# A change to a kernel

A Trainium2 kernel in Tile. Each change is traced through the code before it is run; then its result is given, and at the end why.

## The inputs

From the reference program:

~~~python
D_MODEL = 1024
BATCH = 1
SEQ = 1024
DEPTH = 1
CHUNK = 64
Q_BLOCK = 128
SB_HEAD_DIM = 64
SB_HEADS = D_MODEL // 128
SB_WIDTH = SB_HEADS * SB_HEAD_DIM
SSM_WIDTH = D_MODEL // 2
SSM_GROUP = 16
SSM_GROUPS = SSM_WIDTH // SSM_GROUP
SSM_STATE = 64
N_MEM = 256
XA_HEADS = 4
XA_HEAD_DIM = D_MODEL // XA_HEADS
D_FF = 11 * D_MODEL // 4
CONV_WIDTH = 3
RMS_EPS = 1e-6
IN_WIDTH = 3 * SB_WIDTH + SSM_WIDTH + 2 * D_MODEL
kernel_name = "hybrid_stickbreak_s5_memxattn_convffn"
_drawn_inputs = setup_inputs
def setup_inputs(seed: int = 0) -> dict:
    key = jax.random.key(seed)
    ks = jax.random.split(key, 32)
    L, D, G, P, C = DEPTH, D_MODEL, SSM_GROUPS, SSM_STATE, SSM_GROUP
    gain = lambda k: 1.0 + _normal(k, (L, D), 0.05)
    return {
        "x": _normal(ks[0], (BATCH, SEQ, D), 1.0),
        "mem": _normal(ks[1], (BATCH, N_MEM, D), 1.0),
        "norm_mix_pre": gain(ks[2]),
        "norm_mix_post": gain(ks[3]),
        "w_in": _normal(ks[4], (L, D, IN_WIDTH), D ** -0.5),
        "b_gate": _normal(ks[5], (L, 2 * D), 0.01),
        "ssm_a_re": -0.5 + _normal(ks[6], (L, G, P), 0.01),
        "ssm_a_im": jnp.pi * jnp.arange(P, dtype=jnp.float32)[None, None, :] + _normal(ks[7], (L, G, P), 0.01),
        "ssm_log_dt": jax.random.uniform(ks[8], (L, G), jnp.float32, math.log(1e-3), math.log(1e-1)),
        "ssm_b_re": _normal(ks[9], (L, G, P, C), (2 * C) ** -0.5),
        "ssm_b_im": _normal(ks[10], (L, G, P, C), (2 * C) ** -0.5),
        "ssm_c_re": _normal(ks[11], (L, G, C, P), (2 * P) ** -0.5),
        "ssm_c_im": _normal(ks[12], (L, G, C, P), (2 * P) ** -0.5),
        "ssm_d": _normal(ks[13], (L, SSM_WIDTH), 1.0),
        "ssm_w_glu": _normal(ks[14], (L, SSM_WIDTH, SSM_WIDTH), SSM_WIDTH ** -0.5),
        "ssm_b_glu": _normal(ks[15], (L, SSM_WIDTH), 0.01),
        "w_branch_attn": _normal(ks[16], (L, SB_WIDTH, D), SB_WIDTH ** -0.5),
        "w_branch_ssm": _normal(ks[17], (L, SSM_WIDTH, D), SSM_WIDTH ** -0.5),
        "w_out": _normal(ks[18], (L, D, D), D ** -0.5),
        "norm_xa_pre": gain(ks[19]),
        "norm_xa_post": gain(ks[20]),
        "norm_mem": gain(ks[21]),
        "xa_wq": _normal(ks[22], (L, D, D), D ** -0.5),
        "xa_wk": _normal(ks[23], (L, D, D), D ** -0.5),
        "xa_wv": _normal(ks[24], (L, D, D), D ** -0.5),
        "xa_wo": _normal(ks[25], (L, D, D), D ** -0.5),
        "norm_ffn_pre": gain(ks[26]),
        "norm_ffn_post": gain(ks[27]),
        "ffn_w_up": _normal(ks[28], (L, D, 2 * D_FF), D ** -0.5),
        "ffn_conv_w": _normal(ks[29], (L, CONV_WIDTH, 2 * D_FF), CONV_WIDTH ** -0.5),
        "ffn_conv_b": _normal(ks[30], (L, 2 * D_FF), 0.01),
        "ffn_w_down": _normal(ks[31], (L, D_FF, D), D_FF ** -0.5),
    }
def setup_inputs(seed=0):
    import zlib
    import numpy as np
    out = dict(_drawn_inputs(seed))
    spreads = {}
    factors = {'b_gate': 8.0,
     'ssm_a_re': 64.0,
     'ssm_b_re': 3.708,
     'ssm_b_im': 3.676,
     'ssm_c_re': 3.647,
     'ssm_c_im': 3.682,
     'ssm_b_glu': 33.472,
     'ffn_conv_b': 7.978}
    for name, (base, spread) in spreads.items():
        noise = np.random.default_rng([zlib.crc32(name.encode()), seed]).standard_normal(out[name].shape)
        drawn = base * np.exp(spread * noise) if base else spread * noise
        out[name] = __import__('jax').numpy.asarray(drawn.astype(out[name].dtype))
    for name, factor in factors.items():
        out[name] = (out[name] * factor).astype(out[name].dtype)
    return out
~~~

## The kernel

This version passes the check below. Parts that the changes do not touch are left out, as marked.

~~~python
import heapq
import itertools
import math
from contextlib import ExitStack, contextmanager
import concourse.bass as bass
import concourse.tile as tile
from concourse import mybir
from concourse.masks import make_identity
from concourse._compat import with_exitstack
F32 = mybir.dt.float32
F32R = mybir.dt.float32r
BF16 = mybir.dt.bfloat16
# ... lines 13 to 21 left out
NF = 22
# ... lines 23 to 38 left out
def kernel_body(ctx: ExitStack, tc: tile.TileContext, a: dict, out: bass.AP, dbg=None):
# ... lines 40 to 42 left out
    const = ctx.enter_context(tc.tile_pool(name="const", bufs=1, side="left"))
    wpool = ctx.enter_context(tc.tile_pool(name="wpool", bufs=6, side="left"))
    dpool = ctx.enter_context(tc.tile_pool(name="dpool", bufs=1, space=DRAM))
    ha = ctx.enter_context(tc.tile_pool(name="ha", bufs=4, side="left"))
# ... lines 47 to 55 left out
    sd = [dpool.tile([7, P, 512], F32, name=f"sd{q}") for q in range(NF // 2)]
    td = [dpool.tile([4, P, 512], F32, name=f"td{q}") for q in range(NF // 2)]
# ... lines 58 to 74 left out
    pr_ = wr.enter_context(tc.tile_pool(name="pr", bufs=1, side="left"))
# ... lines 76 to 111 left out
        ws = wpool.tile([P, 1024], F32, tag="ws", name="ws", bufs=WS)
# ... lines 113 to 137 left out
    def projN_steps(acc, chunks, stat, lo=None, order=None, have=None):
        have = {} if have is None else have
        order = order or range(len(chunks))
        for c in order:
# ... lines 142 to 144 left out
            for k2 in range(2):
                k = 2 * c + k2
                for i in range(len(acc)):
                    sh, sl = stat(i, k)
                    mm3(acc[i], sh, sl, wh[:, k2 * 512:(k2 + 1) * 512], wl[:, k2 * 512:(k2 + 1) * 512],
                        c == order[0] and k2 == 0, c == order[-1] and k2 == 1)
# ... lines 151 to 158 left out
        def __call__(self, slots=1):
# ... lines 160 to 184 left out
    by_time.enter_context(tc.manual_schedule(engines={mybir.EngineType.PE, mybir.EngineType.Activation,
                                                      mybir.EngineType.DVE, mybir.EngineType.Pool}))
# ... lines 187 to 204 left out
            self.ws = wpool.tile([P, 1024], F32, tag="ws", name="ws", bufs=WS)
# ... lines 206 to 272 left out
    px = wx.enter_context(tc.tile_pool(name="px", bufs=1, side="left"))
    rf, ra = ExitStack(), ExitStack()
    rf.enter_context(banks(f=(512, 2)))
    ra.enter_context(banks(keep="f", m=(512, 6)))
    pa = ra.enter_context(tc.tile_pool(name="pa", bufs=1, side="right"))
    r0 = ExitStack()
    p0 = r0.enter_context(tc.tile_pool(name="p0", bufs=1, side="right", reuse_waits="tile"))
    rp = ExitStack()
    pq = rp.enter_context(tc.tile_pool(name="pq", bufs=1, side="right", reuse_waits="tile"))
# ... lines 282 to 371 left out
        at(t_, lambda _, go=go, args=args: go(*args))
# ... lines 373 to 384 left out
        line(t_, (lambda t=t: square(t), 1.6), (lambda t=t: rate(t), 0))
# ... lines 386 to 505 left out
    line(u_begin + 6.5, (lambda: in_out(1), 1.0), (rp.close, 0))
    tabs, wof, fof, eof, uof, rof, ttof = {}, {}, {}, {}, {}, {}, {}
    sh4 = [P, 4, 8, 16]
    def open_t():
        r0.close()
        open_t.pool = rt.enter_context(tc.tile_pool(name="pt", bufs=1, side="right", reuse_waits="tile"))
# ... lines 512 to 665 left out
    def open_b():
        nonlocal Tt
        wx.close()
        pb.append(rs.enter_context(tc.tile_pool(name="pb", bufs=1, side="left", reuse_waits="tile")))
        open_b.pool = rt.enter_context(tc.tile_pool(name="pt2", bufs=1, side="right", reuse_waits="tile"))
# ... lines 671 to 733 left out
    def open_g():
        rt.close()
        open_g.pool = rg.enter_context(tc.tile_pool(name="pg", bufs=1, side="right", reuse_waits="tile"))
# ... lines 737 to 745 left out
        at(t0, lambda _, i=i: y_high(i))
# ... lines 747 to 774 left out
    rs.close()
    rg.close()
    ra.close()
    rb = ExitStack()
    rb.enter_context(banks(keep="f", z=(512, 2), w=(512, 2), o=(512, 2)))
    rqk = ExitStack()
    pqk = rqk.enter_context(tc.tile_pool(name="pqk", bufs=2, side="right", reuse_waits="tile"))
    rat = ExitStack()
    pat = rat.enter_context(tc.tile_pool(name="pat", bufs=2, side="right", reuse_waits="tile"))
# ... lines 784 to 904 left out
    held = groups.pop()
    for g, (_, go, args, took) in enumerate(groups):
        fill((22, 25, 28, 31)[g] if g < 4 else 38 + round((len(fills) - 38) * (g - 4) / (len(groups) - 4)))
        at(t, lambda t, go=go, args=args: go(t, *args))
# ... lines 909 to 969 left out
            self.raw = self.raw() if self.raw else wpool.tile([P, 1024], F32, tag="ws", name="ws", bufs=WS)
# ... lines 971 to 983 left out
    def open_c():
        rat.close()
        pool_of["c"] = rc_.enter_context(tc.tile_pool(name="pc", bufs=2, side="right", reuse_waits="tile"))
# ... lines 987 to 1101 left out
    def open_5():
        nonlocal hb
        rc_.close()
        rqk.close()
        wr.close()
        hb = ctx.enter_context(tc.tile_pool(name="hb", bufs=4, side="left", reuse_waits="tile"))
        pool_of["5"] = p5 = r5.enter_context(tc.tile_pool(name="p5", bufs=1, side="right", reuse_waits="tile"))
# ... lines 1109 to 1240 left out
    by_time.close()
    r5.close()
    rb.close()
    rf.close()
    mk, mv = mem_kv
    rps = ExitStack()
    rps.enter_context(banks(m=(512, 4), a=(512, 4)))
# ... lines 1248 to 1259 left out
    p6 = r6.enter_context(tc.tile_pool(name="p6", bufs=1, side="right", reuse_waits="tile"))
# ... lines 1261 to 1263 left out
    p6a = r6a.enter_context(tc.tile_pool(name="p6a", bufs=1, side="right", reuse_waits="tile"))
# ... lines 1265 to 1274 left out
        ws = wpool.tile([P, 1024], F32, tag="ws", name="ws", bufs=WS)
# ... lines 1276 to 1382 left out
    by_hand = ctx.enter_context(ExitStack())
    by_hand.enter_context(tc.manual_schedule(engines={mybir.EngineType.PE}))
# ... lines 1385 to 1398 left out
    r6a.close()
    rps.close()
    rps.enter_context(banks(t=(512, 2), p=(512, 6)))
    p6b = r6.enter_context(tc.tile_pool(name="p6b", bufs=1, side="right", reuse_waits="tile"))
# ... lines 1403 to 1474 left out
    class Pair:
# ... lines 1476 to 1479 left out
            self.wg = wpool.tile([P, 1024], F32, tag="ws", name="wg", bufs=WS)
            dma(self.wg, a["ffn_up_T"][self.p])
        def load_at(self, n, dst):
            setattr(self, n, dst)
            dma(dst, a["ffn_up_T"][self.p + (NF if n == "wv" else 0)])
        def load_v(self):
            self.wv = p7.tile([P, 1024], F32, tag="wv", name="wv")
            dma(self.wv, a["ffn_up_T"][NF + self.p])
        def add(self, name, x, y):
            self.t[name] = t = p7.tile([P, 512], F32, tag="tt", name="t" + name, bufs=4)
            V.tensor_tensor(t, x, y, op=ALU.subtract)
            return t
        def load_first(self, n):
            w = p6b.tile([P, 1024], F32, name=n) if n == "wv" else wpool.tile([P, 1024], F32, tag="ws", name=n, bufs=WS)
            setattr(self, n, w)
            dma(w, a["ffn_up_T"][self.p + (NF if n == "wv" else 0)])
# ... lines 1496 to 1510 left out
        def operand(self, prod):
            bm = wpool.tile([P, 2, 512], F32R, tag="w", name="bm")
            lo_, hi_ = slice(0, 512), slice(512, 1024)
            if prod in (1, 2, 3):
                w, sl, n = {1: (self.wg, lo_, self.p), 2: (self.wg, hi_, self.p), 3: (self.wv, hi_, NF + self.p)}[prod]
# ... lines 1516 to 1539 left out
    order = []
    for p in range(1, NF):
        order += [(p, 1), (p - 1, 4), (p, 5), (p, 6), (p, 2), (p, 7), (p, 3)]
    order[-7:] = [(NF - 1, 1), (NF - 2, 4)] + [(NF - 1, n) for n in (6, 5, 7, 2, 4, 3)]
    pairs = [Pair(p) for p in range(NF)]
    ops, accs, todo = {}, {}, iter(order)
# ... lines 1546 to 1553 left out
    FULL = slice(0, 512)
    PART = slice(0, 384), slice(384, 512)
    def product(p, prod, cols=FULL):
        bm = ops[p, prod]
        pieces = [(quad[LEFT[prod]], cols, cols)]
        if prod == 3 and cols == PART[0]:
            pieces = [(quad["S4a"], slice(0, 256), slice(0, 256)), (quad["S4"], slice(256, 384), slice(256, 384))]
        if prod in (1, 2, 5) and cols.start == 0:
            accs[p, prod] = ps("p")
        whole = accs[p, {1: 1, 6: 1, 7: 1, 4: 1, 2: 2, 5: 5, 3: 5}[prod]]
        alone = prod in (1, 2, 5) or (p, prod) == (0, 4)
        for q, to, cs in pieces:
            for k in range(4):
                ks, acc = slice(k * P, (k + 1) * P), whole[:, to]
                T.matmul(acc, bm[:, 0, ks], q[:, 0, k, cs], start=alone and k == 0, stop=False, skip_group_check=True)
                T.matmul(acc, bm[:, 0, ks], q[:, 1, k, cs], start=False, stop=False, skip_group_check=True)
                T.matmul(acc, bm[:, 1, ks], q[:, 0, k, cs], start=False, stop=k == 3, skip_group_check=True)
        right, b = {1: (0, 0), 2: (0, 0), 3: (1, 0), 6: (1, 0), 5: (1, 1), 7: (1, 1), 4: (0, 1)}[prod]
        first = p == 0 and prod != 4
        def part(x):
            return x[:, cols.start // P:cols.stop // P]
        src = whole[:, cols].rearrange("p (c t) -> p c t", t=P)
        if (p, prod) == (0, 4):
            V.tensor_tensor(block(0, 0, 1), src, block(1, 1, 1), op=ALU.add)
        elif prod in (5, 6, 4) or prod == (2 if p == 0 else 1):
            C.copy(part(block(p, right, b)), src)
        elif first:
            C.copy(part(block(1, right, b)), src)
        else:
            dst = block(p, right, b)
            V.tensor_tensor(dst, src, dst, op=ALU.add)
    BACK, ON = (1, 1, 2, 3, 0), (0, 0, 1, 2, 3)
    pairs[0].load_first("wv")
    st = unit(3, "p", (BACK, ON))
    pump(st, 5)
    both(2)
    pump(st, 9)
    drain(turn(2, 0))
    pump(st, 4)
    drain(turn(2, 1))
    pump(st, 3)
    pairs[0].load_first("wg")
    pairs[1].load_g()
    pairs[0].first_sums()
    pump(st, 4)
    drain(pairs[0].first(1, 2))
    pump(st, 4)
    lows = {n: pairs[0].first(n) for n in (5, 3, 6, 7)}
    pump(lows[5])
    pump(lows[3])
    go = ([p6.tile([P, D], F32, tag="xn", name="xr", bufs=2) for _ in range(2)],
          [p6.tile([P, 2], F32, tag="ss", name="ss", bufs=4) for _ in range(2)], [])
    for i in range(2):
        dma(go[0][i], x1_d[6 + i])
    drain(st)
    uu = hb.tile([P, 4, S], F32, tag="hb", name="uu")
    tail = ExitStack()
    tail.enter_context(tc.manual_schedule(engines={mybir.EngineType.Activation, mybir.EngineType.DVE}))
    xr3, ss3, r3 = go
    unit_out(3, 0, gain=False)
    unit_out(3, 1, gain=False)
    drain(lows[5])
    pump(lows[6])
    o3 = rows_rate(3)
    unit_out(3, 0, square=False)
    unit_out(3, 1, square=False)
    drain(lows[6])
    for i in range(2):
        V.scalar_tensor_tensor(yu[3][i], yu[3][i], o3[:, i:i + 1], xr3[i], op0=ALU.mult, op1=ALU.add)
    def rate3(i):
        C.activation(xr3[i], yu[3][i], AF.Square, accum_out=ss3[i][:, 0:1])
        r3.append(rstd_of(p6, ss3[i]))
    def norm3(i):
        V.scalar_tensor_tensor(xr3[i], yu[3][i], r3[i], gfp, op0=ALU.mult, op1=ALU.mult)
        xn_of[3, i] = xr3[i]
    product(0, 1, PART[0])
    product(0, 2, PART[0])
    rate3(0)
    drain(lows[3])
    norm3(0)
    rate3(1)
    for i in range(2):
        C.dma_start(x2_d[6 + i], yu[3][i])
    product(0, 5, PART[0])
    pump(lows[7])
    drain(lows[7])
    norm3(1)
    product(0, 6, PART[0])
    product(0, 3, PART[0])
    drain(turn(3, 0))
    st = turn(3, 1)
    pump(st, 2)
    product(0, 7, PART[0])
    product(0, 2, PART[1])
    pump(st)
    product(0, 1, PART[1])
    pump(st)
    product(0, 5, PART[1])
    product(0, 6, PART[1])
    drain(st)
    product(0, 3, PART[1])
    for j in range(2):
        dma(f(quad["S4"][:, j, :, 0:256]), f(quad["S4a"][:, j]))
    product(0, 7, PART[1])
# ... lines 1658 to 1663 stand in the diff
    wv12 = p7.tile([P, 2, D], F32, tag="dr", name="wv12")
    pairs[1].load_at("wv", wv12[:, 0])
    pairs[2].load_at("wv", wv12[:, 1])
    cw = p7.tile([P, 4, 2 * NF], F32, name="cw")
    dma(cw, a["ffn_conv"])
    for n in range(LEAD):
        prep()
        if n == 1:
            pairs[2].load_g()
    conv = {}
    g_of = {}
    dr, st_ = {}, {}
    def c_scale(p, right):
        n = NF * right + p
        if right:
            c = p7.tile([P, S], F32, tag="cv", name="cv")
        else:
            c = p7.tile([P, S], F32, tag="cg", name="cg", bufs=3)
        conv[p, right] = c
        C.activation(c, place(p, right), AF.Identity, bias=cw[:, 3, n:n + 1], scale=cw[:, 2, n:n + 1])
    def c_tap(p, right, lag):
        n, c, u = NF * right + p, conv[p, right], place(p, right)
        V.scalar_tensor_tensor(c[:, lag:], u[:, :S - lag], cw[:, 2 - lag, n:n + 1], c[:, lag:],
                               op0=ALU.mult, op1=ALU.add)
    def c_gelu(p):
        C.activation(conv[p, 0], conv[p, 0], AF.Gelu_apprx_tanh)
    def c_mul(p):
        g_of[p] = g = conv.pop((p, 0))
        V.tensor_tensor(g, g, conv.pop((p, 1)), op=ALU.mult)
    def keep(dst, x, y, op):
        t = p7.tile([P, 512], F32, tag="st", name="st", bufs=5)
        V.tensor_tensor(t, x, y, op=op)
        dma(dst, t)
        return t
    def down_left(q, part):
        g0, g1 = g_of[2 * q], g_of[2 * q + 1]
        h0, h1 = slice(0, 512), slice(512, S)
        if part == 0:
            dma(sd[q][1], g1[:, h0])
            dma(sd[q][0], g0[:, h0])
            st_[q] = keep(sd[q][4], g0[:, h1], g1[:, h1], ALU.add)
            keep(sd[q][6], g0[:, h0], g0[:, h1], ALU.subtract)
            dma(sd[q][3], g1[:, h1])
        else:
            s2 = keep(sd[q][5], st_.pop(q), g0[:, h0], ALU.subtract)
            keep(sd[q][2], g1[:, h0], s2, ALU.subtract)
            g_of.pop(2 * q), g_of.pop(2 * q + 1)
    def down_load(q):
        dr[q] = p7.tile([P, 2, D], F32, tag="dr", name="dr")
        for j in range(2):
            dma(dr[q][:, j], a["ffn_down"][2 * q + j])
    def down_right(q, part):
        b = dr[q]
        h0, h1 = slice(0, 512), slice(512, D)
        if part == 0:
            st_["d", q] = keep(td[q][0], b[:, 0, h1], b[:, 0, h0], ALU.subtract)
            keep(td[q][2], b[:, 1, h1], b[:, 0, h1], ALU.subtract)
        else:
            t2 = keep(td[q][1], b[:, 1, h1], st_.pop(("d", q)), ALU.subtract)
            keep(td[q][3], b[:, 1, h0], t2, ALU.subtract)
            dr.pop(q)
    def chores(w, r):
        p, m = w - 1, w - 2
        live, done = 0 <= p < NF, 0 <= m < NF
        q = m // 2
        if m == 0 and r in (4, 6):
            down_right(0, r // 2 - 2)
        if r == (0 if m else 1) and done:
            c_mul(m)
        slot = r - 2 if p == 0 else r
        one = int(p < NF - 1)
        if live and slot == 0:
            c_scale(p, one)
        elif live and slot == 1:
            c_tap(p, one, 1)
        elif live and slot == 2:
            c_tap(p, one, 2)
            c_scale(p, 1 - one)
        elif live and slot == 3:
            c_tap(p, 1 - one, 1)
        elif live and slot == 4:
            c_tap(p, 1 - one, 2)
        if live and p and slot == 5:
            c_gelu(p)
        if (w, r) == (2, 0):
            c_gelu(0)
        if r == 0 and m > 0 and done:
            (down_left if m % 2 else down_right)(q, 0)
        elif r == 4 and m > 0 and done:
            (down_left if m % 2 else down_right)(q, 1)
            if m % 2 and q + 1 < NF // 2:
                down_load(q + 1)
    ring = []
    steps2 = [(prod, q) for prod in (2, 1, 5, 6, 3, 7, 4) for q in range(NF // 2)]
    raws, view = [], []
    def load2():
        prod, q = steps2[len(raws)]
        n = len(raws)
        raw = (p7.tile([P, 2, 512], F32, tag="wv", name="raw") if n == 2 else
               wpool.tile([P, 2, 512], F32, tag="ws" if n < 2 else "w", name="raw", bufs=WS if n < 2 else 6))
        raws.append(raw)
        h0, h1 = slice(0, 512), slice(512, D)
        dma(raw[:, 0], sd[q][prod - 1])
        dma(raw[:, 1], {1: a["ffn_down"][2 * q][:, h0], 2: a["ffn_down"][2 * q + 1][:, h0],
                        3: a["ffn_down"][2 * q + 1][:, h1], 4: td[q][3], 5: td[q][0], 6: td[q][1], 7: td[q][2]}[prod])
    def ring_add():
        if len(ring) < 6:
            pool, tag = ((hb, "hb"), (ha, "ha"))[len(ring) in (2, 3, 5)]
            ring.append(pool.tile([P, 2, 2, 2, 512], F32R, tag=tag, name="dn"))
    def prep2():
        n = len(view)
        if n // 2 == len(ring):
            ring_add()
        v = ring[(n // 2) % 6][:, n % 2]
        view.append(v)
        split(v[:, 0], v[:, 1], raws[n])
        raws[n] = None
    def ahead(i):
        for _ in range(2):
            if len(raws) < min(len(steps2), i + AHEAD + 4, 10 if i < 4 else 999):
                load2()
        for _ in range(2):
            if len(view) < min(len(raws), i + AHEAD + 1):
                prep2()
    last = len(order) - 1
    for s in range(last + 1):
        prep()
        w, r = 1 + s // 7, s % 7
        if r == 4 and w + 2 < NF:
            pairs[w + 2].load_g()
        if r == 2 and 2 < w + 1 < NF:
# ... lines 1795 to 1800 stand in the diff
            continue
        if s == last - 4:
            seam = ExitStack()
            seam.enter_context(tc.manual_schedule(engines={mybir.EngineType.Activation}))
        product(*order[s])
        chores(w, r)
        for _ in range(3 if s == last - 4 else 1):
            load2()
        if s in (last - 2, last - 1):
            prep2()
    rps.close()
    rps.enter_context(banks(d=(512, 8)))
    bank_b = [ps("d") for _ in range(4)]
    bank_a = [ps("d") for _ in range(4)]
    for _ in range(6):
        ring_add()
    y = [ha.tile([P, 4, D], F32, tag="ha", name="y0"), None]
    h0, h1 = slice(0, 512), slice(512, D)
    def mm_step(acc, v, tiles, first, last):
        for i in tiles:
            sl = slice(i * P, (i + 1) * P)
            T.matmul(acc[i], v[:, 0, 0, sl], v[:, 0, 1], start=first, stop=False, skip_group_check=True)
            T.matmul(acc[i], v[:, 0, 0, sl], v[:, 1, 1], start=False, stop=False, skip_group_check=True)
            T.matmul(acc[i], v[:, 1, 0, sl], v[:, 0, 1], start=False, stop=last, skip_group_check=True)
    def out_row(i, t, ss, two, gain=lambda: None):
        xt = p8.tile([P, D], F32, tag="x2t", name="x2t", bufs=3)
        dma(xt, x2_d[t])
        rr = rstd_of(p8, ss, two=two)
        gain()
        yt = y[t // 4][:, i]
        for sl in ((slice(0, D),) if t < KT - 1 else (h0, h1)):
            V.scalar_tensor_tensor(yt[:, sl], yt[:, sl], rr, xt[:, sl], op0=ALU.mult, op1=ALU.add)
            dma(out[t * P:(t + 1) * P, sl], yt[:, sl])
    def sums():
        return p8.tile([P, 2], F32, tag="ss", name="ss", bufs=6)
    def tail0():
        for i in range(4):
            ss = sums()
            jk = p8.tile([P, D], F32, tag="jk", name="jk", bufs=2)
            C.activation(jk, y[0][:, i], AF.Square, accum_out=ss[:, 0:1])
            V.tensor_tensor(y[0][:, i], y[0][:, i], gfo, op=ALU.mult)
            yield
            out_row(i, i, ss, False)
            yield
    i2, t0 = 0, None
    for prod in (2, 1, 5, 6, 3, 7):
        acc = bank_b if prod in (2, 5, 3) else bank_a
        for k in range(NF // 2):
            ahead(i2)
            if i2 == 0:
                chores(NF, 1)
                chores(NF, 2)
            elif i2 == 1:
                chores(NF, 3)
            elif i2 == 2:
                chores(NF, 4)
                chores(NF, 5)
            elif i2 == 3:
                chores(NF + 1, 0)
            elif i2 == 4:
                chores(NF + 1, 4)
                seam.close()
                r7.close()
                r8 = ExitStack()
                p8 = r8.enter_context(tc.tile_pool(name="p8", bufs=1, side="right", reuse_waits="tile"))
                gfo = gain_row(p8, "g_ffn_post")
                y[1] = hb.tile([P, 4, D], F32, tag="hb", name="y1")
            if t0 is not None and k % 2:
                pump(t0, 2)
            mm_step(acc, view[i2], range(4), prod in (2, 1, 5) and k == 0, k == NF // 2 - 1)
            view[i2] = None
            i2 += 1
        for i in range(4):
            if prod == 2:
                C.copy(y[0][:, i, h0], acc[i])
            elif prod == 5:
                C.copy(y[1][:, i, h1], acc[i])
            elif prod == 6:
                C.copy(y[0][:, i, h1], acc[i])
            else:
# ... lines 1881 to 1886 left out
    for i in range(4):
        for k in range(NF // 2):
# ... lines 1889 to 1895 left out
            mm_step(bank_a, view[i2 + k], (i,), False, k == NF // 2 - 1)
# ... lines 1897 to 1900 left out
    r8.close()
    rps.close()
# ... lines 1903 to 1908 left out
def layout(i):
# ... lines 1910 to 1924 left out
    are, aim = i["ssm_a_re"].T, i["ssm_a_im"].T
# ... lines 1926 to 1942 left out
    o["ffn_conv"] = cwb.reshape(4, 2 * NF, P).transpose(2, 0, 1)
    o["ffn_down"] = i["ffn_w_down"].reshape(NF, P, D)
# ... lines 1945 to 1958 left out
~~~

## The check

Each version is built for the chip and then run in the instruction-level simulator with its race detector on. The run must end, and the outputs must be finite and agree with the reference within bounds. A version can fail by a data race, a semaphore race, a deadlock, NaN or inf, wrong values, a read of memory that it has not written, or a refusal by the build. The simulator fills memory that was never written with NaN and refuses most reads of bytes that still belong to an earlier tile. Tile gives a tile its slot at its first write; tiles of one tag take their slots in the order in which the code first writes them, while other ready work may be reordered; a deadlock over slots is found when the kernel is built. The race detector takes semaphore waits and drains, with what follows from them, as order. Queue order serves between TensorE's matmuls and transposes, except in the row-tile case below; on another engine it does not order a compute instruction's write after an earlier compute instruction's read, whatever the distance. It also counts as data races, when nothing orders them, two engines on one PSUM bank and 32-partition quadrant, reads included; two matmuls from different row tiles of one tiling mode into one bank and quadrant; and two Pool instructions in which different Q7 cores both read or both write the same 16 partitions, the cores being counted from each operand's start partition. A wait on an engine's compute instruction covers its earlier compute instructions. Most reads of SBUF or PSUM bytes last written under another tensor's name are refused, padding included.

## Change 1, to the kernel above

~~~diff
--- before.py
+++ after.py
@@ -1658,6 +1658,7 @@
     for right, b in ((0, 0), (1, 0), (1, 1)):
         V.tensor_tensor(block(0, right, b), block(0, right, b), block(1, right, b), op=ALU.add)
     tail.close()
+    tail.enter_context(tc.manual_schedule(engines={mybir.EngineType.Activation}))
     r6.close()
     r7 = ExitStack()
     p7 = r7.enter_context(tc.tile_pool(name="p7", bufs=1, side="right", reuse_waits="tile"))
@@ -1795,6 +1796,12 @@
             pairs[w + 1].load_v()
         if s == 9:
             down_load(0)
+        if s < 9:
+            product(*order[s])
+            chores(w, r)
+            continue
+        if s == 9:
+            tail.close()
         if s < last - 4:
             chores(w, r)
             product(*order[s])
~~~

### Trace

1. The diff by hunk.
 - Hunk 1: after `tail.close()`, `tail` is re-entered with a manual schedule on Activation alone, before `r6.close()` and the opening of `p7`.
 - Hunk 2: for s = 0..8 the body becomes `product(*order[s])` then `chores(w, r)` then `continue`, instead of chores first. At s = 9 `tail.close()` ends the manual region. It touches the blocks written by products, PSUM tag "p", and p7 tags "cv", "cg" and "dr".

2. Is reusing `tail` legal Python? An `ExitStack` may be entered again after `close()`, and s reaches 9 because `last` is far above it. The region therefore spans p7's opening, the `prep()` calls, and trips 0 to 8.

3. Does the swap change values? With `w, r = 1 + s // 7, s % 7`, the order is (1,1), (0,4), (1,5), (1,6), (1,2), (1,7), (1,3), then (2,1), (1,4).
 - s = 1: (0,4) writes `block(0, 0, 1)`; chores has slot = r - 2 = -1, so no conv work.
 - s = 2: (1,5) copies to `block(1, 1, 1)`; chores runs `c_scale(0, 1)`, reading `place(0, 1)`.
 - s = 6: (1,3) writes `block(1, 1, 0)`; chores runs `c_tap(0, 0, 2)`, reading `place(0, 0)`.
 - s = 7: (2,1) copies to `block(2, 0, 0)`; `c_tap(0, 0, 2)` is already traced, so even if block 2 shares bytes with block 0 the last read comes earlier. Chores reads `place(1, 1)`.
 - s = 8: (1,4) adds into `block(1, 0, 1)`; `c_tap(1, 1, 1)` reads right = 1, another half.
 `block` and `place` are in left-out lines, but in no trip does the product name the pair and side that its chores read, so the swap itself keeps the values.

4. Can Activation in program order always advance? The tiles that its instructions write first need slots. `c_scale` with right = 1 takes `p7.tile([P, S], F32, tag="cv", name="cv")` with no bufs argument, and p7 has `bufs=1`: one slot. With right = 0 it takes "cg" with `bufs=3`.

5. Uses of "cv", by hand. `one = int(p < NF - 1)` is 1 for p = 0 and p = 1.
 - Pair 0: slot 0 falls at r = 2, so `c_scale(0, 1)` at s = 2 takes the only "cv" slot. Taps on it follow at s = 3 and 4, and `c_scale(0, 0)` at s = 4 takes a "cg" slot. The last reader of the "cv" tile is `c_mul(0)`: `V.tensor_tensor(g, g, conv.pop((p, 1)), op=ALU.mult)`.
 - `c_mul(m)` runs when `r == (0 if m else 1) and done`; for m = 0 that is w = 2, r = 1, thus s = 8.
 - Pair 1: p = 1 at w = 2, slot = r, so `c_scale(1, 1)` runs at s = 7 and first-writes a second "cv" tile.

6. Does the s = 7 write wait for the s = 8 multiply? A tile's slot is released after all its accessors, and `c_mul(0)` is one. So `c_scale(1, 1)` on Activation waits for `c_mul(0)` on DVE.

7. What does `c_mul(0)` need? Its `g` is `conv[0, 0]`, which `c_gelu(0)` rewrites in place on Activation. That is traced by `if (w, r) == (2, 0): c_gelu(0)` in the same chores call, s = 7, below the `slot == 0` branch. In Activation's program order, then, `c_scale(1, 1)` comes first and `c_gelu(0)` second.

8. The cycle: `c_scale(1, 1)` waits for the "cv" slot, the slot for `c_mul(0)`, `c_mul(0)` for `c_gelu(0)`, and `c_gelu(0)` stands behind `c_scale(1, 1)` on an engine held to program order. Before the change Activation was not under a manual schedule here, so the ready gelu could be moved ahead of the blocked scale. The region ends only at s = 9, so both s = 7 instructions are inside. DVE being free to reorder does not help, as its multiply lacks its input.

9. Is it only this pair? For m > 0, `c_mul(m)` is traced at r = 0 above the `slot == 0` branch, and `c_gelu(p)` is traced at slot 5 of the previous w, so later pairs are in a workable order. The first "cv" tile at s = 2 has a fresh slot and its pool's space follows `r6.close()`, whose accesses are earlier. The trouble is confined to the handover from pair 0 to pair 1.

10. Weighing: values and overlaps close. The slot cycle needs no particular timing, since a one-slot tag and a fixed Activation order produce it on every schedule. A deadlock over slots is found when the kernel is built, so it precedes any simulated fault. The forecast is a deadlock at `c_scale(1, 1)`.

Verdict before the run: it deadlocks (chance of passing: 4 in 100).

### Result

The version deadlocked.

~~~text
DeadlockException: Deadlock detected!
Tile dr_9959 (needed by I-9960, InstDMACopy from kernel.py::1715) is waiting for a slot of tag 'dr' (without tag= or offset=, a tile's tag is its name) of pool 'p7' (bufs=1); all of that tag's slots are held by wv12_9745.
Tile wv_10122 (needed by I-10123, InstDMACopy from kernel.py::1487) is waiting for a slot of tag 'wv' (without tag= or offset=, a tile's tag is its name) of pool 'p7' (bufs=1); all of that tag's slots are held by wv_9957.
Tile wg_10165 (needed by I-10166, InstDMACopy from kernel.py::1481) is waiting for a slot of tag 'ws' of pool 'wpool' (bufs=2); all of that tag's slots are held by wg_10004, wg_9856.
Tile t4_10142 (needed by I-10143, InstTensorTensor from kernel.py::1490) is waiting for a slot of tag 'tt' of pool 'p7' (bufs=4); all of that tag's slots are held by t1_10000, t2_10028, t3_10070, t4_9981.
Tile cv_9931 (needed by I-9932, InstActivation from kernel.py::1684) is waiting for a slot of tag 'cv' (without tag= or offset=, a tile's tag is its name) of pool 'p7' (bufs=1); all of that tag's slots are held by cv_9830.
If the tiles on a line above must be live at the same time, raise bufs= for their tag or give some of them another tag.
  line 1962, in kernel: with tile.TileContext(nc) as tc:
~~~

## Trying a fix

Steps 5 to 8 found this: cv_9931, needed by the activation I-9932, is the second "cv" tile, and cv_9830 is pair 0's, holding p7's one slot. The repair has to put `c_gelu(0)` ahead of `c_scale(1, 1)` in Activation's order.

~~~diff
--- before.py
+++ after.py
@@ -1732,4 +1732,6 @@
         if r == (0 if m else 1) and done:
             c_mul(m)
+        if (w, r) == (2, 0):
+            c_gelu(0)
         slot = r - 2 if p == 0 else r
         one = int(p < NF - 1)
@@ -1747,6 +1749,4 @@
         if live and p and slot == 5:
             c_gelu(p)
-        if (w, r) == (2, 0):
-            c_gelu(0)
         if r == 0 and m > 0 and done:
             (down_left if m % 2 else down_right)(q, 0)
~~~

At s = 7 the gelu now stands before the blocked scale, and its input is complete because `c_tap(0, 0, 2)` is traced at s = 6. DVE is not under a manual schedule there, so `c_mul(0)` can run and free "cv". No tile or byte is added. The waits on "dr", "wv", "ws" and "tt" look like consequences of the stalled engine; a separate cycle through left-out `prep` lines is the remaining risk. Chance of passing: 88 in 100.

The patched version passed the check.

The run confirms that the order of the gelu and the scale was the fault, and that the waits on "dr", "wv", "ws" and "tt" only followed from it. It shows nothing on a chip, where the patched version was not run. The patch cures the fault for the check and keeps both hunks of the change. It gives up only the freedom to trace the second "cv" scale ahead of the gelu. One detail of the cause: "p7's one slot" is the one slot of tag "cv"; "cg" has `bufs=3`.

## Why change 1 failed

The deciding rule is that a slot is free only after its tile's last accessor, so an engine held to the code's order may not place the next holder's first write ahead of its own work which that accessor needs. It follows from the code and the message. The passing kernel traced the same order, but Activation was not under a manual schedule there, so the ready gelu could go first.

On a chip. The build stops while the instructions are being ordered, so no program exists and nothing reaches a chip.

The trace in hindsight. The forecast was right. Step 8 decided it, on steps 5 to 7, which hold when recounted. One detail of step 3 is false: for (1, 4) `product` takes the `prod in (5, 6, 4)` branch, so `C.copy` copies into `block(1, 0, 1)` and nothing is added; the block named is right, so the forecast does not change. Step 3's finding on values rested in part on `block` and `place`, which are left out. The deadlock left it open, and the pass of the patched version, which keeps the swapped order for s = 0 to 8, bears it out.

To carry over. When an engine is put under a manual schedule, list the first writes on it of tiles that must take over a slot from an earlier tile, whatever the number of slots, and check that everything the earlier tile's accessors need from that engine is traced before that write.
